# A change to a kernel

A Trainium2 kernel in raw Bass. Each change is traced through the code before it is run; then its result is given, and at the end why.

## The inputs

From the reference program:

~~~python
D_MODEL = 1024
BATCH = 1
SEQ = 256
DEPTH = 2
GRID_W = 64
CTX_LEN = 256
N_EVEN = (DEPTH + 1) // 2
N_ODD = DEPTH // 2
MIX_WIDTH = D_MODEL
DA_HEADS = 4
DA_DK = 64
DA_DV = 2 * DA_DK
MLA_HEADS = 4
MLA_NOPE = 128
MLA_ROPE = 64
MLA_V = 128
MLA_Q_LORA = 256
MLA_KV_LORA = 128
EV_IN = 3 * DA_HEADS * 2 * DA_DK + MLA_Q_LORA + MLA_KV_LORA + MLA_ROPE
NA_HEADS = 16
NA_DH = 64
NA_KH = 8
NA_KW = 16
D_FF = -(-8 * D_MODEL // (3 * 256)) * 256
ROPE_THETA = 10000.0
Q_BLOCK = 128
EPS = 1e-6
NEG_INF = -1e30
CHUNK = 64
PE_DIM = 256
M_HEADS = 4
M_DK = 256
M_DV = 256
M_QK = M_HEADS * M_DK
M_V = M_HEADS * M_DV
CONV_K = 4
R_HEADS = 4
R_DK = 256
R_DV = 512
R_QK = R_HEADS * R_DK
R_V = R_HEADS * R_DV
ROPE_BASE = 10000.0
D_FF_2 = 4 * D_MODEL
IN_SIZES = (M_QK, M_QK, M_V, M_V, M_HEADS, M_HEADS, R_QK, R_QK, R_V, R_V, D_MODEL, D_MODEL)
N_IN = M_QK * 2 + M_V * 2 + M_HEADS * 2 + R_QK * 2 + R_V * 2 + D_MODEL * 2
F_GATE_OFFSET = M_QK * 2 + M_V * 2 + M_HEADS
def setup_inputs(seed=0):
    out = dict(first_inputs(seed))
    for name, value in second_inputs(seed + 1).items():
        if name != "x":
            out[name + "_2"] = value
    return out
def setup_inputs(seed=0):
    import zlib
    import numpy as np
    out = dict(_drawn_inputs(seed))
    spreads = {}
    factors = {'da_q_g': 5.784,
     'da_k_g': 5.042,
     'da_lq1': 200.0,
     'da_lk1': 3.212,
     'da_lq2': 3.305,
     'mla_q_a_g': 8.0,
     'mla_kv_a_g': 5.48,
     'mla_q_g': 8.0,
     'mla_k_g': 8.0,
     'mla_kr_g': 8.0,
     'na_q_g': 8.0,
     'na_k_g': 8.0,
     'na_rpb': 5.832,
     'conv_b_2': 8.0,
     'm_norm_g_2': 3.234,
     'r_norm_g_2': 3.182,
     'b_ff2_2': 3.392,
     'norm3_g_2': 21.02,
     'b_ff1_2': 3.148}
    for name, (base, spread) in spreads.items():
        noise = np.random.default_rng([zlib.crc32(name.encode()), seed]).standard_normal(out[name].shape)
        drawn = base * np.exp(spread * noise) if base else spread * noise
        out[name] = __import__('jax').numpy.asarray(drawn.astype(out[name].dtype))
    for name, factor in factors.items():
        out[name] = (out[name] * factor).astype(out[name].dtype)
    return out
~~~

## The kernel

This version passes the check below. Parts that the changes do not touch are left out, as marked.

~~~python
import itertools
from contextlib import ExitStack
import numpy as np
import concourse.bass as bass
from concourse import mybir
ALU = mybir.AluOpType
ACT = mybir.ActivationFunctionType
F32 = mybir.dt.float32
F32R = mybir.dt.float32r
AX_X = mybir.AxisListType.X
P = 128
D = 1024
# ... lines 13 to 30 left out
KC = 4
CHUNK = KC * NC_
FF_PARTS = ((4, 4, 3), (11,))
MOD_PARTS = (((0, 1, 2, 3), (4, 5, 6, 7, 10, 11), (8, 9)), (tuple(range(12)),))
MOD_PACKS = [(0, (0, 1, 2, 3)), (0, (4, 5, 6, 7)), (0, (10, 11)), (0, (8, 9)),
# ... lines 36 to 43 left out
HI_RING = 3
AHEAD = HI_RING - 1
# ... lines 46 to 55 left out
TABS = [("ident", 128), ("sel_c", 2 * PACK), ("ones", 128), ("cos", 64), ("sin", 64), ("cosT", 256), ("sinT", 256),
        ("decay", 4 * 384), ("mask", 384)]
def spans(items):
    at, out = 0, {}
# ... lines 60 to 63 left out
def tables():
# ... lines 65 to 68 left out
    put("ident", np.eye(P))
# ... lines 70 to 92 left out
        self.sem, self.name, self.plan, self.count = sem, name, plan, 0
    def now(self, *step, by=1):
        self.count += by
        self.plan[(self.name, step)] = self.count
        return self.sem, by
    def after(self, *step):
        return self.sem, self.plan.get((self.name, step), 1)
    def alias(self, *step):
        self.plan[(self.name, step)] = self.count
# ... lines 102 to 150 left out
def build_program(nc, plan, ins, out):
    x_d, ctx_d, chunks_d, cols_d, rows_d, tabs_d, modb_d, rel_d, brows_d, bgate_d, wgate_d, nrows_d, pT_d, u_d = ins
    ctx = ExitStack()
    with ctx:
# ... lines 155 to 189 left out
        gt = rowt[0:4, 0:1280].rearrange("p (a t) -> p a t", a=5)
# ... lines 191 to 201 left out
        bgate = place("bgate", 4)[0][0:4, :].rearrange("p (l g) -> p l g", l=2)
# ... lines 203 to 208 left out
        PS = ctx.enter_context(nc.psum_tensor("PS", [P, 8, 512], F32))
# ... lines 210 to 215 left out
        ident = tab("ident")
# ... lines 217 to 291 left out
        projected = ev("projected")
# ... lines 293 to 312 left out
        gate_abs, gate_act, gate_scan, gate_turned, gate_cols = (ev("gate_abs"), ev("gate_act"), ev("gate_scan"),
                                                                ev("gate_turned"), ev("gate_cols"))
# ... lines 315 to 367 left out
        def _(pe):
            reader = {}
            state = {"c": 0, "b": 0, "m": 0, "unturned": None}
            split = []
            def claim(*banks):
                for b in banks:
                    if b in reader:
                        pe.wait_ge(*reader.pop(b))
            def take_raw(st, l):
                c = state["c"]
                state["c"] += 1
                plan.setdefault(("first chunk", st, l), c)
                pe.wait_ge(*w_in[c % RING].after(c))
                return c, ring[:, c % RING, :].rearrange("p (k n) -> p k n", k=KC)
            def take_chunk(st, l, k_tiles=KC):
                c = state["c"]
                state["c"] += 1
                plan.setdefault(("first chunk", st, l), c)
# ... lines 386 to 389 left out
            def used(c):
                projected.alias("used", c)
            def ends(mm, c, st, l, j, g=0):
                mm.then_inc(*projected.now(st, l, j, g))
                plan[("last chunk", st, l, j)] = c
# ... lines 395 to 401 left out
            def project_tok(st, l, n, k_tiles, lhs, groups=1, freed=stored, n0=0, biased=False, need=None, between=None,
                            width=NC_, tiles_of=None, side=None, deep=None):
                deep = deep or range(-(-k_tiles // KC))
                for j in range(n0, n0 + n):
# ... lines 406 to 408 left out
                    for kg in deep:
# ... lines 410 to 413 left out
                        if by_tile:
                            claim(*(b for g in range(groups) for b in (2 * (g % 2), 2 * (g % 2) + 1)))
# ... lines 416 to 419 left out
                            mm.then_inc(*projected.now(("chunk", c)))
                        elif tiles_of and j == n0:
                            pe.wait_ge(*copied_v.after(tiles_of, KD - 1))
                        for g in range(0 if by_tile else groups):
                            pair = (j * groups + g) % 2 if side is None else side
                            if kg == 0:
                                claim(2 * pair, 2 * pair + 1)
# ... lines 427 to 430 left out
                            if kg == (k_tiles - 1) // KC:
                                ends(mm, c, st, l, j, g)
                                reader[2 * pair] = reader[2 * pair + 1] = freed.after(st, l, j, g)
                            elif g == groups - 1:
                                mm.then_inc(*projected.now(("chunk", c)))
# ... lines 436 to 438 left out
            def project_feat(st, l, n, rhs, freed, width=256, k_tiles=KD, n0=0, need=None, between=None, tiles_of=None,
# ... lines 440 to 443 left out
                for j, kg in steps:
# ... lines 445 to 447 left out
                    last = kg == (k_tiles - 1) // KC
                    by_tile = tiles_of and j == n0 and kg == 0
                    if by_tile:
                        claim(*(banks_of(width, j, i)[0] for i in range(4 // per)))
# ... lines 452 to 457 left out
                    elif tiles_of and j == n0:
                        pe.wait_ge(*copied_v.after(tiles_of, KD - 1))
                    for s in range(0 if by_tile else 4):
                        bank, at = banks_of(width, j if side is None else side, s // per)[0], s % per * width
                        if kg == 0 and at == 0:
                            claim(bank)
# ... lines 464 to 466 left out
                        if last and at + width == 512:
                            mm.then_inc(*projected.now(st, l, j, s // per))
                            reader[bank] = freed(j, s // per)
                    if last:
                        plan[("last chunk", st, l, j)] = c
                    else:
                        mm.then_inc(*projected.now(("chunk", c)))
# ... lines 474 to 480 left out
            def sum_of_squares(key, tiles, columns=False):
                acc, n, b = sums[tiles][0], tiles * P, 7
                pe.wait_ge(*x_summed.after(key, KD - 1))
                claim(b)
# ... lines 485 to 490 left out
                reader[b] = std_ready.after(key)
            def root_of_squares(key, tiles, bank=7):
                acc, n = sums[tiles][0], tiles * P
                pe.wait_ge(*x_summed.after(key, KD - 1))
                claim(bank)
# ... lines 496 to 500 left out
                reader[bank] = scaled.after(key, KD - 1)
            def root_of_parts(key):
                acc, _, sq = sums[2]
                claim(7)
# ... lines 505 to 514 left out
                reader[7] = scaled.after(key, KD - 1)
# ... lines 516 to 528 left out
            def turn(key, nb, tiles, src, ready=None, b0=0):
                kind = copies[key][4]
                for b in range(b0, b0 + nb):
                    bank = turn_bank(key, b)
                    claim(bank)
                    for t in range(tiles):
                        if ready and b == b0:
                            pe.wait_ge(*ready(t))
                        mm = pe.transpose(PS[:, bank, t * P:(t + 1) * P], src(b, t), ident)
                    mm.then_inc(*turned.now(key, b))
                    if kind == "plain":
                        reader[bank] = (copied_s if b % 2 else copied_v).after(key, b)
                    elif kind == "one":
                        reader[bank] = copied_s.after(key, b)
                    else:
                        reader[bank] = copied_v.after(key, b)
            def turn_halves(key, nb, src):
                for b in range(nb):
                    bank = turn_bank(key, b)
                    claim(bank)
                    for t in range(4):
                        for half in range(2):
                            mm = pe.matmul(PS[64 * half:64 * half + 64, bank, t * P:(t + 1) * P], src(b, t, half), ident,
                                           start=True, stop=True, skip_group_check=True)
                    mm.then_inc(*turned.now(key, b))
                    reader[bank] = (copied_s if b % 2 else copied_v).after(key, b)
# ... lines 555 to 560 left out
            def attend(at_start, at_step):
                probT = {ph: probsT[ph].rearrange("p (b k) -> p b k", b=2) for ph in ("da", "mla")}
                def scores(ph, u):
# ... lines 564 to 566 left out
                    claim(*range(s, s + n))
# ... lines 568 to 571 left out
                    for i in range(n):
                        reader[s + i] = exp_ready.after(ph, u)
                def turn_probs(ph, u):
                    _, b, _, slot = attention_banks(ph, u)
                    pe.wait_ge(*(exp_ready if ph == "mla" else probs_ready).after(ph, u))
                    claim(b)
                    for j in range(units[ph][u]["nk"] // P):
                        keys = slice(j * P, (j + 1) * P)
                        prob = mix4[:, u % 2, :] if ph == "da" else probs[ph][:, slot, 0, :]
                        mm = pe.transpose(PS[:, b, keys], prob[:, keys], ident)
                    mm.then_inc(*probs_turned.now(ph, u))
                    reader[b] = probsT_ready.after(ph, u)
                def values(ph, u):
# ... lines 585 to 587 left out
                    claim(b)
# ... lines 589 to 593 left out
                    reader[b] = y_out.after(ph, u)
# ... lines 595 to 606 left out
            def attend_pairs():
                us = units["na"]
                probT = probsT["na"].rearrange("p (b i k) -> p b i k", b=2, i=2)
                def scores(u):
                    s = pair_banks(u)[0]
                    claim(s, s + 1)
# ... lines 613 to 616 left out
                    reader[s] = reader[s + 1] = exp_ready.after("na", u)
                def turn_probs(u, i):
                    b = pair_banks(u)[1][i]
                    pe.wait_ge(*probs_ready.after("na", u, i))
                    claim(b)
                    for j in range(4):
                        keys = slice(j * P, (j + 1) * P)
                        mm = pe.transpose(PS[:, b, keys], probs["na"][:, u % 2, i, keys], ident)
                    mm.then_inc(*probs_turned.now("na", u, i))
                    reader[b] = probsT_ready.after("na", u, i)
                def values(u):
                    b = pair_banks(u)[2]
                    claim(b)
# ... lines 630 to 635 left out
                    reader[b] = y_out.after("na", u)
# ... lines 637 to 646 left out
            def mod_turn():
# ... lines 648 to 652 left out
                claim(4)
# ... lines 654 to 660 left out
            def mod_chunk():
# ... lines 662 to 668 left out
                i, last = MOD_PACKS[n][1].index(j), len(MOD_PACKS[n][1]) - 1
                b = 5 + n % MOD_BANKS
                first = i == 0 and kg == 0
                if first:
                    mod_turn()
                    claim(b)
                c, w = take_raw("mod", l)
                at = 2 * (PACK - 1 - i)
                for kt in range(4):
                    mm = pe.matmul(PS[32 * kt:32 * kt + 32, b, :], cond[:, 4 * kg + kt, at:at + 32], w[:, kt, :],
                                   start=first, stop=i == last and kg == 1, skip_group_check=True)
                if i == last and kg == 1:
                    mm.then_inc(*projected.now("mod", n))
                    reader[b] = mod_rows.after(n)
                    state["unturned"] = n
                else:
                    mm.then_inc(*projected.now(("chunk", c)))
                used(c)
            def mod_end(l, part):
                mod_turn()
                reader[4] = mod_stored.after(l, part)
# ... lines 690 to 693 left out
            def lora(st, first, k_tiles, width):
                c, w = take_chunk(st, 0, 1)
                for t in range(4):
                    pair = t % 2
                    claim(2 * pair, 2 * pair + 1)
# ... lines 699 to 704 left out
                    reader[2 * pair] = reader[2 * pair + 1] = stored_s.after(st, 0, t, 0)
# ... lines 706 to 758 left out
            def swiglu(l, tiles):
# ... lines 760 to 764 left out
                for part, n in enumerate(FF_PARTS[l]):
                    project_feat("ffn_in", l, n, hT[tiles], n0=n0, tiles_of=tiles_of, between=between, width=width,
                                 freed=lambda j, i: (unit_acted if i < first_u else stored).after("ffn_in", l, j, i))
                    last = part == len(FF_PARTS[l]) - 1
                    if l == 0 and last:
                        mod_end(1, 0)
                    project_feat("ffn_out", l, 2, ffT[l], n0=2 * part, k_tiles=2 * n, width=width,
                                 freed=updated("ffn_out", l), between=between if l or not last else None,
# ... lines 773 to 804 left out
            def scores_pair(l, kind, h, qkT):
                b = 4 if kind == "m" else 4 + h % 2
                claim(b)
# ... lines 808 to 813 left out
                reader[b] = probs_ready.after(kind, l, h)
# ... lines 815 to 818 left out
            def values_pair(l, kind, h, val, dv):
                pe.wait_ge(*probs_ready.after(kind, l, h))
                pb = SCR[:, 384 * (h % 2):384 * (h % 2) + 384]
                claim(6, 7)
                for t in range(2):
                    blocks = [pb[:, 0:128]] if t == 0 else [pb[:, 128:256], pb[:, 256:384]]
                    for s, lhs in enumerate(blocks):
                        mm = pe.matmul(PS[:, 6 + t, 0:dv], lhs, val(s, h), start=s == 0, stop=s == len(blocks) - 1)
                mm.then_inc(*attended.now(kind, l, h))
                reader[6] = reader[7] = y_out.after(kind, l, h)
            for l in range(2):
                lhs = tokens(hT[2])
                for j in range(4):
                    if j == 0:
                        project_feat("mqk", l, 1, hT[2], freed=evicted("mqk", l), side=0, need=copied(("n1", l)), deep=[0])
                        project_tok("mv", l, 1, KD, lhs, biased=True, side=1, deep=[0])
                        sum_of_squares(("n1", l), 2, True)
                    project_feat("mqk", l, 1, hT[2], freed=evicted("mqk", l), n0=j, side=0, need=None if j else copied(("n1", l)),
                                 deep=None if j else [1])
                    if j == 0:
                        if l == 0:
                            pe.wait_ge(*wgate_ready.after())
                        claim(4)
                        for kt in range(KD):
                            at = l * 4 * KD * R_H + kt * R_H
                            lanes = wg_[:, at:at + P]
                            mm = pe.matmul(PS[:, 4, :].rearrange("p (h t) -> p h t", h=2), lanes, x_both[:, :, kt, :],
# ... lines 846 to 862 stand in the diff
                    scores_pair(l, "m", h, mqkT)
                    project_tok("rv", l, 1, KD, lhs, n0=h, biased=True)
                    if h >= 1:
                        values_pair(l, "m", h - 1, mv_of, MV_W)
                project_tok("rg", l, 1, KD, lhs, biased=True)
                values_pair(l, "m", R_H - 1, mv_of, MV_W)
                project_tok("rg", l, 3, KD, lhs, n0=1, biased=True)
                pe.wait_ge(*qk_ready.after("rqk", l, 3, 0))
                def turn_ym(g):
                    turn(("ym", l), 4, 2, lambda b, t: hm[t][:, b * P:(b + 1) * P],
                         ready=lambda t: y_ready.after("ym", l), b0=4 * g)
                for h in range(R_H):
                    scores_pair(l, "r", h, rqkT)
                    project_tok("gm" if h < 2 else "gr", l, 1, KD, lhs, n0=h % 2, biased=True,
                                between=at_steps({0: lambda: turn_ym(0)}) if h == 3 else None)
                    if h >= 1:
                        values_pair(l, "r", h - 1, rv_of, 512)
                turn_ym(1)
                values_pair(l, "r", R_H - 1, rv_of, 512)
                def turn_yr(g):
                    turn(("yr", l), 4, 2, lambda b, t: hr[t][:, b * P:(b + 1) * P],
                         ready=lambda t: y_ready.after("yr", l, g // 2), b0=4 * g)
                def turn_mg(g):
                    turn(("mg", l), 4, 2, lambda b, t: merged[:, t, b * P:(b + 1) * P],
                         ready=lambda t: stored.after("w_br", l, g, 0), b0=4 * g)
# ... lines 888 to 894 left out
                for part in range(2):
# ... lines 896 to 898 left out
                    for nb in range(2):
                        for kg in range(4):
# ... lines 901 to 903 left out
                            for s in range(4):
                                bank, at = 4 + 2 * nb + s // 2, s % 2 * 256
                                if part == 0 and kg == 0 and at == 0:
                                    claim(bank)
# ... lines 908 to 911 left out
                                if part == 1 and kg == 3 and at:
                                    mm.then_inc(*projected.now("ff2", l, nb, s // 2))
                                    reader[bank] = x_ready.after("ff2", l, nb, s // 2)
                            if part == 1 and kg == 3:
                                plan[("last chunk", "ff2", l, nb)] = c
                            else:
                                mm.then_inc(*projected.now(("chunk", c)))
# ... lines 919 to 921 left out
                for b in range(4):
                    claim(b)
# ... lines 924 to 928 left out
                    mm.then_inc(*projected.now("w_pe", l, 0, b))
                    reader[b] = tok_acted.after("w_pe", l, b)
                plan[("last chunk", "w_pe", l, 0)] = c
# ... lines 932 to 938 left out
        def _(sp):
            def first(st, l):
                return plan.get(("first chunk", st, l), -9)
# ... lines 942 to 945 left out
            for c in range(1, n_chunks):
# ... lines 947 to 949 left out
                if c == 2 * len(MOD_PARTS[0][0]) + 3:
# ... lines 951 to 953 left out
                    sp.dma_start(bgate[:, :, :], bgate_d).then_inc(*wgate_in.now(by=16))
                if c >= RING:
                    sp.wait_ge(*projected.after("used", c - RING))
                for part in range(2):
                    if c == first("w_out", 1) + 1 + part:
                        sp.wait_ge(*(projected.after("od_kv", 1, 3, 1) if part else turned.after("nak", 7)))
# ... lines 960 to 966 left out
                for l in range(2):
                    if c == first("mqk", l) + RING:
# ... lines 969 to 972 left out
                for l in range(2):
                    if c == first("rqk", l) + RING:
                        sp.wait_ge(*gate_scan.after(l))
                        if l:
                            sp.wait_ge(*stored.after("w_br", 0, 1, 0))
                        sp.dma_start(u_d, gt[:, 3, :]).then_inc(*u_out.now(l, by=16))
# ... lines 979 to 996 left out
        def _(act):
            def link(ins, e=act_chain, *key):
                ins.then_inc(*e.now(*key))
                act.wait_ge(e.sem, e.count)
            chunks = plan["split chunks"]
            place_of = {c: i for i, c in enumerate(chunks)}
            state = {"split": 0}
            def split_to(last):
                while state["split"] < min(last + 1, len(chunks)):
# ... lines 1006 to 1009 left out
                    if i >= HI_RING:
                        act.wait_ge(*projected.after("used", chunks[i - HI_RING]))
# ... lines 1012 to 1014 left out
            def split_before(st, l):
                split_up_to(plan["first chunk", st, l] + AHEAD - 1)
            def split_for(st, l, j):
                split_up_to(plan["last chunk", st, l, j] + AHEAD)
            def copy_turned(key, b0=0, nb=None):
                blocks, tiles, width, dst, kind = copies[key]
                for b in range(b0, b0 + (nb or blocks)):
# ... lines 1022 to 1026 left out
                    elif kind == "parts":
# ... lines 1028 to 1140 left out
            def modulation(n):
                act.wait_ge(*projected.after("mod", n))
# ... lines 1143 to 1145 left out
            def swiglu(l, tiles):
                for j in range(11):
# ... lines 1148 to 1151 left out
                    for i in range(1 if l else 2):
                        n = j if l else 2 * j + i
                        act.wait_ge(*projected.after("ffn_in", l, j, i))
# ... lines 1155 to 1174 left out
            first_ev = place_of[plan["first chunk", "ev_in", 0]]
# ... lines 1176 to 1199 left out
            for t in range(4):
                act.wait_ge(*projected.after("uq", 0, t, 0))
# ... lines 1202 to 1210 left out
            for t in range(4):
                act.wait_ge(*projected.after("ukv", 0, t, 0))
# ... lines 1213 to 1241 left out
            first = place_of[plan["first chunk", "w_out", 0]]
# ... lines 1243 to 1294 left out
            for l in range(2):
                split_for("mqk", l, 0)
                deviation(("n1", l), 2, True)
                def silu(j):
                    act.wait_ge(*qk_ready.after("mqk", l, j, 0))
                    act.activation(mqkT[:, 4 * j:4 * j + 4, :], mqkT[:, 4 * j:4 * j + 4, :],
                                   ACT.Silu).then_inc(*qk_ready_act.now("m", l, j))
                for j in range(4):
                    conv_in = conv_ins[j % 2]
                    after = place_of[plan["last chunk", "mqk", l, j]]
                    split_to(after + AHEAD + 1)
                    act.wait_ge(*scaled.after("mqk", l, j))
                    act.wait_ge(*(qk_ready.after("mqk", l, j - 2, 0) if j >= 2 else const_ready.after("pad", l)))
# ... lines 1308 to 1311 left out
                    link(ins, unit_acted, "mqk", l, j, 0)
# ... lines 1313 to 1318 left out
                    split_to(after + AHEAD + 2)
                    if j == 1:
                        act.wait_ge(*gate_abs.after(l))
                        link(act.activation(gt[:, 2, :], gt[:, 2, :], ACT.Exp, scale=-1.0))
                        link(act.activation(gt[:, 2, :], gt[:, 2, :], ACT.Ln, bias=small[0:4, 60:61], scale=1.0), gate_act, l)
# ... lines 1324 to 1326 left out
                act.wait_ge(*gate_turned.after(l))
                act.activation(small[:, 32:40], PS[:, 5, 8:16], ACT.Exp, scale=-1.0)
                act.activation(small[:, 24:32], PS[:, 5, 0:8], ACT.Copy).then_inc(*gate_cols.now(l))
                in_place("mo", l, 1, mo, ACT.Sigmoid, 1)
                rope_in = SCR[:, 0:1024].rearrange("p (s t) -> p s t", s=4)
                for j in range(4):
                    split_to(place_of[plan["last chunk", "rqk", l, j]] + AHEAD + (j < 3))
# ... lines 1334 to 1357 left out
                first_bm = place_of[plan["first chunk", "w_bm", l]]
# ... lines 1359 to 1370 left out
                first_br = place_of[plan["first chunk", "w_br", l]]
# ... lines 1372 to 1391 left out
                for b in range(4):
                    act.wait_ge(*projected.after("w_pe", l, 0, b))
# ... lines 1394 to 1411 left out
        def _(dve):
            def link(ins, e=vec_chain, *key):
                ins.then_inc(*e.now(*key))
                dve.wait_ge(e.sem, e.count)
            chunks = plan["split chunks"]
            place_of = {c: i for i, c in enumerate(chunks)}
            made = [0]
            def lo_to(last):
                while made[0] < min(last + 1, len(chunks)):
                    i = made[0]
                    made[0] += 1
                    c = chunks[i]
                    dve.wait_ge(*hi_ready.after(c))
                    dve.tensor_tensor(w_lo[:, c % RING, :], ring[:, c % RING, :], w_hi[:, i % HI_RING, :].bitcast(F32),
                                      ALU.subtract).then_inc(*lo_ready.now(c))
            def lo_for(st, l, j):
                c = plan["last chunk", st, l, j]
                lo_to(max(i for i, n in enumerate(chunks) if n <= c + AHEAD))
            def copy_turned(key, b0=0, nb=None):
                blocks, tiles, width, dst, kind = copies[key]
                for b in range(b0, b0 + (nb or blocks)):
# ... lines 1433 to 1440 left out
                    dve.tensor_tensor(lo, src, hi.bitcast(F32), ALU.subtract).then_inc(*copied_v.now(key, b))
            def split(pair, src):
                link(dve.tensor_copy(pair[0], src))
                return dve.tensor_tensor(pair[1], src, pair[0].bitcast(F32), ALU.subtract)
# ... lines 1445 to 1457 left out
            def norm_mod(key, tiles, lead=2, mod=None, at_tile=None, ahead=None):
# ... lines 1459 to 1463 left out
                dve.tensor_tensor(sums[tiles][2][0].rearrange("p (t d) -> p t d", t=tiles),
                                  ident.unsqueeze(1).to_broadcast([P, tiles, P]),
# ... lines 1466 to 1471 left out
                def low(k):
                    dve.wait_ge(*copied_s.after(key, k))
                    hi, lo = (a[:, k, :] for a in hT[tiles])
                    dve.tensor_tensor(lo, full[tiles][:, k, :], hi.bitcast(F32), ALU.subtract).then_inc(*copied_v.now(key, k))
# ... lines 1476 to 1487 left out
            def norm_shifted(key):
                dve.wait_ge(*std_ready.after(key))
                link(dve.reciprocal(stat[:, 4:6], stat[:, 0:2]))
                dve.tensor_tensor(sums[2][2][0].rearrange("p (t d) -> p t d", t=2), ident.unsqueeze(1).to_broadcast([P, 2, P]),
# ... lines 1492 to 1497 left out
                for k in range(KD):
# ... lines 1499 to 1502 left out
                    dve.scalar_tensor_tensor(lo, full[2][:, k, :], modc[1][:, 24 + k, 0:1], hi.bitcast(F32), ALU.add,
                                             ALU.subtract).then_inc(*copied_v.now(key, k))
            def finish(key, ks, write=True):
                for k in ks:
                    if write:
                        dve.wait_ge(*copied_s.after(key, k))
                        hi, lo = (a[:, k, :] for a in hT_of(key))
                        dve.scalar_tensor_tensor(lo, X[:, 0, k, :], gain_of(key, k), hi.bitcast(F32), ALU.mult,
                                                 ALU.subtract).then_inc(*copied_v.now(key, k))
# ... lines 1512 to 1539 left out
            def rope(x5, t, tmp):
# ... lines 1541 to 1550 left out
                dve.tensor_tensor(x1, a, b, ALU.subtract)
# ... lines 1552 to 1594 left out
            def attend_pairs():
# ... lines 1596 to 1617 left out
                def outs(u):
# ... lines 1619 to 1621 left out
                    dve.tensor_tensor(lo, PS[:, pair_banks(u)[2], 0:P], hi.bitcast(F32), ALU.subtract).then_inc(*y_out.now("na", u))
# ... lines 1623 to 1656 left out
            def residual(st, l, kind, j0=0, key=None, before_bank=None):
# ... lines 1658 to 1662 left out
                for j in range(2):
                    for i in range(2 if l else 4):
# ... lines 1665 to 1667 left out
                        elif i == 0:
                            lo_for(st, l, j0 + j)
                        dve.wait_ge(*projected.after(st, l, j0 + j, i))
# ... lines 1671 to 1692 left out
            def store(st, l, n, groups, dst, n0=0):
                for j in range(n0, n0 + n):
                    if st != "ev_in":
                        lo_for(st, l, j)
                    for g in range(groups):
                        pair = (j * groups + g) % 2
                        o = dst(j, g)
                        dve.wait_ge(*projected.after(st, l, j, g))
                        dve.tensor_copy(o, pair_view(pair)[:, :, 0:o.shape[2]]).then_inc(*stored.now(st, l, j, g))
            def swiglu(l, tiles, key):
                width = tiles * P
                n0 = 0
                at = 0 if l else place_of[plan["first chunk", "ffn_in", 0]]
                for part, n in enumerate(FF_PARTS[l]):
                    for j in range(n0, n0 + n):
                        if l:
                            lo_for("ffn_in", l, j)
                        else:
                            lo_to(at + 2)
                            at += 2
                        for i in range(1 if l else 2):
# ... lines 1714 to 1718 left out
                            dve.wait_ge(*projected.after("ffn_in", l, j, u))
# ... lines 1720 to 1730 left out
                    else:
                        residual("ffn_out", l, 5, 2 * part, None,
                                 lambda j, i: lo_to(at + 2 * j + (1 if i < 2 else 2)))
# ... lines 1734 to 1741 left out
            ev = place_of[plan["first chunk", "ev_in", 0]]
            norm_mod(("mix", 0), 4, KD, (0, 0), None, lambda: lo_to(ev))
            lo_to(ev + 1)
# ... lines 1745 to 1762 left out
            lo_to(ev + 2)
# ... lines 1764 to 1767 left out
            lo_to(ev + 3)
# ... lines 1769 to 1773 left out
            lo_to(ev + 4)
            def da_rms(key, z, gain):
                by_head = z.rearrange("p t (g d) -> p t g d", d=64)
                for g in range(2):
                    if g:
                        lo_to(ev + (7 if key == "dak" else 5))
# ... lines 1780 to 1789 left out
            lo_to(ev + 6)
# ... lines 1791 to 1794 left out
            lo_to(ev + 8)
# ... lines 1796 to 1800 left out
            lo_to(ev + 9)
# ... lines 1802 to 1808 left out
            link(dve.tensor_tensor(small[:, 22:23], small[:, 21:22], small[:, 20:21], ALU.subtract))
# ... lines 1810 to 1828 left out
            def at_step(i):
# ... lines 1830 to 1834 left out
                if i in (6, 9):
                    lo_to(ev + 8 + i // 3)
# ... lines 1837 to 1841 left out
            residual("w_out", 0, 2, 0, ("ffn", 0), lambda j, i: lo_to(ev + steps.get((j, i), 0)))
            norm_mod(("ffn", 0), 4, 2, (0, 2), lambda k: lo_to(ev + 15) if k == 5 else None)
# ... lines 1844 to 1866 left out
            def biased(st, l, n, dst, n0=0, side=None):
                for j in range(n0, n0 + n):
# ... lines 1869 to 1871 left out
                    dve.wait_ge(*projected.after(st, l, j, 0))
# ... lines 1873 to 1881 left out
            def norm_m(l):
# ... lines 1883 to 1885 left out
                for t in range(2):
                    for h in range(R_H):
                        i = t * R_H + h
                        o = hm[t][:, h * 256:(h + 1) * 256]
                        ins = dve.tensor_scalar(o, o, stat[:, 128 + 2 * i:129 + 2 * i], stat[:, 152 + i:153 + i],
                                                ALU.subtract, ALU.mult)
                link(ins)
                lo_to(place_of[plan["last chunk", "rg", l, 0]] + AHEAD + 1)
# ... lines 1894 to 1900 left out
            def norm_r(l):
# ... lines 1902 to 1907 left out
                first_bm = place_of[plan["first chunk", "w_bm", l]]
                for part in range(2):
# ... lines 1910 to 1914 left out
                    if part == 0:
                        merge_m(l, 0)
                        lo_to(first_bm + 3)
            def gained(l, j):
                dve.wait_ge(*tok_acted.after("rg", l, j, 0))
                cols = slice(512 * j, 512 * j + 512)
                gain = G[:, 1024:3072][:, cols].unsqueeze(1).to_broadcast([P, 2, 512])
                link(dve.tensor_tensor(rg[:, :, cols], rg[:, :, cols], gain, ALU.mult))
            def merge_m(l, j):
                dve.wait_ge(*projected.after("w_bm", l, j, 0))
                if j == 0:
                    dve.wait_ge(*tok_acted.after("gr", l, 1, 0))
                cols = slice(j * 512, (j + 1) * 512)
                dve.tensor_tensor(merged[:, :, cols], pair_view(j), gm[:, :, cols],
                                  ALU.mult).then_inc(*stored.now("w_bm", l, j, 0))
            def wide(buf):
                return lambda j: buf[:, :, j * 512:(j + 1) * 512]
            for l in range(2):
                lo_to(place_of[plan["first chunk", "mqk", l]] + 3)
                inverse_root(("n1", l), 2, True)
                rstd = sums[2][1]
                def scale(st, j, bank, o):
                    lo_for(st, l, j)
                    dve.wait_ge(*projected.after(st, l, j, 1))
                    dve.tensor_tensor(o, PS[:, bank:bank + 2, :].rearrange("p b (s t) -> p (b s) t", s=2),
# ... lines 1940 to 1953 stand in the diff
                            wk = cw[:, (l * 4 + k) * 16 + ch:(l * 4 + k) * 16 + ch + 1]
                            ins = dve.scalar_tensor_tensor(o, conv_ins[j % 2][:, s, k:k + 256], wk, o, ALU.mult, ALU.add)
                        if k < 3:
                            link(ins)
                    ins.then_inc(*qk_ready.now("mqk", l, j, 0))
                    st, dst = ("mv", lambda j: mv[:, :, 2 * j:2 * j + 2, 0:256]) if j < 2 else ("mo", wide(mo))
                    if j == 0:
# ... lines 1961 to 1993 stand in the diff
                for j in range(4):
                    scale("rqk", j, 2 * (j % 2), SCR[:, 0:1024].rearrange("p (s t) -> p s t", s=4))
                    if j < 3:
                        lo_to(place_of[plan["last chunk", "rqk", l, j]] + AHEAD + 1)
                    dve.wait_ge(*unit_acted.after("rqk", l, j, 0))
                    x1, x2 = rope_in[:, :, 0, :], rope_in[:, :, 1, :]
                    o = rqkT[:, 4 * j:4 * j + 4, :].rearrange("p (h s) t -> p h s t", s=2)
                    dve.tensor_tensor(tmp[:, 0], x1, cosT, ALU.mult)
                    link(dve.tensor_tensor(tmp[:, 1], x2, sinT, ALU.mult))
                    link(dve.tensor_tensor(o[:, :, 0, :], tmp[:, 0], tmp[:, 1], ALU.subtract))
                    dve.tensor_tensor(tmp[:, 0], x1, sinT, ALU.mult)
                    link(dve.tensor_tensor(tmp[:, 1], x2, cosT, ALU.mult))
                    ins = dve.tensor_tensor(o[:, :, 1, :], tmp[:, 0], tmp[:, 1], ALU.add)
                    ins.then_inc(*qk_ready.now("rqk", l, j, 0))
                    dve.wait_ge(qk_ready.sem, qk_ready.count)
                dve.wait_ge(*gate_cols.after(l))
                dve.wait_ge(*nrows_in.after(l))
                mask = tab("mask")
                def head_stats(key, h, h_buf, width):
                    for t in range(2):
                        i = t * R_H + h
                        link(dve.bn_stats(stat[:, 160 + 6 * t:166 + 6 * t], h_buf[t][:, h * width:(h + 1) * width]))
                        link(dve.bn_aggr(stat[:, 128 + 2 * i:130 + 2 * i], stat[:, 160 + 6 * t:166 + 6 * t]))
                def m_out(h):
                    dve.wait_ge(*attended.after("m", l, h))
# ... lines 2019 to 2079 left out
                first_br = place_of[plan["first chunk", "w_br", l]]
                lo_to(first_br - 2)
# ... lines 2082 to 2084 left out
                lo_to(first_br)
                copy_turned(("yr", l), 4, 4)
                merge_m(l, 1)
                lo_to(first_br + 1)
                copy_turned(("yr", l), 8, 4)
                lo_to(first_br + 2)
                copy_turned(("yr", l), 12, 4)
                for j in range(2):
                    if j == 0:
                        lo_to(first_br + 5)
                    else:
                        lo_to(first_br + 8)
                        copy_turned(("mg", l), 0, 4)
                        lo_to(first_br + 9)
                    dve.wait_ge(*projected.after("w_br", l, j, 0))
# ... lines 2100 to 2103 left out
                lo_to(first_br + 10)
                copy_turned(("mg", l), 4, 4)
                def update(st, key, add):
                    dve.wait_ge(x_ready.sem, x_ready.count)
                    before = []
                    for j in range(2):
                        for i in range(2):
                            if i == 0:
                                lo_for(st, l, j)
                            dve.wait_ge(*projected.after(st, l, j, i))
# ... lines 2114 to 2129 left out
                lo_to(place_of[plan["first chunk", "ff1", l]] + 3)
# ... lines 2131 to 2145 left out
                for n in range(4):
# ... lines 2147 to 2153 left out
                    dve.wait_ge(*projected.after("pe_g", l, n // 2, n % 2))
                    k, t = 2 * n, pe_gate[:, n % 2]
                    dve.tensor_tensor(t, PS[:, n, :].rearrange("p (s t) -> p s t", s=2),
                                      bc(rstd, [P, 2, 256]), ALU.mult).then_inc(*scaled.now("pe_g", l, n))
# ... lines 2158 to 2168 left out
            for k in range(KD):
                dve.scalar_tensor_tensor(full[2][:, k, :], X[:, 0, k, :], gain_of("out", k), rstd, ALU.mult,
# ... lines 2171 to 2259 left out
NAMES = ["x", "ctx", "chunks", "cols", "rows", "tabs", "modb", "rel", "brows", "bgate", "wgate", "nrows", "pT"]
# ... lines 2261 to 2264 left out
    plan = {}
    for _ in range(2):
        nc = bacc.Bacc("TRN2", target_bir_lowering=False, num_devices=1, dynamic_dma_scratch_size=2048)
        ins = [nc.dram_tensor(n + "_in", a.shape, F32, kind="ExternalInput").ap() for n, a in zip(NAMES, arrays)]
# ... lines 2269 to 2273 left out
~~~

## The check

Each version is built for the chip and then run in the instruction-level simulator with its race detector on. The run must end, and the outputs must be finite and agree with the reference within bounds. A version can fail by a data race, a semaphore race, a deadlock, NaN or inf, wrong values, a read of memory that it has not written, or a refusal by the build. The simulator fills memory that was never written with NaN and refuses most reads of bytes that still belong to an earlier tile.

## Change 1, to the kernel above

~~~diff
--- before.py
+++ after.py
@@ -846,17 +846,16 @@
                                            start=kt == 0, stop=kt == KD - 1)
                         mm.then_inc(*projected.now("gates", l, 0, 0))
                         reader[4] = gate_abs.after(l)
-                    if j == 3:
-                        pe.wait_ge(*gate_scan.after(l))
-                        claim(5)
-                        for i in range(2):
-                            for t in range(2):
-                                mm = pe.transpose(PS[:, 5, (2 * i + t) * 4:(2 * i + t) * 4 + 4],
-                                                  gt[:, 4 * i, t * P:(t + 1) * P], ident[0:4, 0:4])
-                        mm.then_inc(*gate_turned.now(l))
-                        reader[5] = gate_cols.after(l)
                     project_tok("mv" if j < 2 else "mo", l, 1, KD, lhs, n0=j % 2, biased=True, side=1,
                                 deep=None if j else [1])
+                    pe.wait_ge(*gate_scan.after(l))
+                    claim(5)
+                    for i in range(2):
+                        for t in range(2):
+                            mm = pe.transpose(PS[:, 5, (2 * i + t) * 4:(2 * i + t) * 4 + 4],
+                                              gt[:, 4 * i, t * P:(t + 1) * P], ident[0:4, 0:4])
+                    mm.then_inc(*gate_turned.now(l))
+                    reader[5] = gate_cols.after(l)
                 project_feat("rqk", l, 4, hT[2], freed=evicted("rqk", l))
                 pe.wait_ge(*qk_ready_act.after("m", l, 3))
                 for h in range(R_H):
@@ -1940,14 +1939,48 @@
                                       bc(rstd, [P, 4, 256]), ALU.mult).then_inc(*scaled.now(st, l, j))
                 def conv_scale(j):
                     scale("mqk", j, 0, SCR[:, 1024 * (j % 2):1024 * (j % 2) + 1024].rearrange("p (s t) -> p s t", s=4))
+                def gate_step(j):
+                    def add_lane(lane, at):
+                        for i in range(2):
+                            ins = dve.tensor_tensor(gt[:, i, :], gt[:, i, :], PS[lane + 32 * i:lane + 32 * i + 4, 4, at:at + 256],
+                                                    ALU.add)
+                        link(ins)
+                    if j == 0:
+                        dve.wait_ge(*projected.after("gates", l, 0, 0))
+                        for i in range(2):
+                            ins = dve.tensor_copy(gt[:, i, :], PS[32 * i:32 * i + 4, 4, 0:256])
+                        link(ins)
+                        add_lane(0, 256)
+                    elif j == 1:
+                        add_lane(64, 0)
+                        for i in range(2):
+                            ins = dve.tensor_tensor(gt[:, i, :], gt[:, i, :], rstd[0:4, :], ALU.mult)
+                        link(ins)
+                        for i in range(2):
+                            ins = dve.tensor_scalar(gt[:, i, :], gt[:, i, :], bgate[:, l, i:i + 1], None, ALU.add)
+                        link(ins)
+                        link(dve.scalar_tensor_tensor(gt[:, 2, :], gt[:, 1, :], -1.0, gt[:, 1, :], ALU.mult, ALU.max), gate_abs, l)
+                    elif j == 2:
+                        dve.wait_ge(*gate_act.after(l))
+                        link(dve.scalar_tensor_tensor(gt[:, 1, :], gt[:, 1, :], 0.0, gt[:, 2, :], ALU.min, ALU.subtract))
+                        link(dve.memset(gt[:, 4, :], 0.0))
+                        link(dve.tensor_tensor_scan(gt[:, 2, :], gt[:, 1, :], gt[:, 4, :], 0.0, ALU.add, ALU.add))
+                        link(dve.tensor_tensor(gt[:, 0, :], gt[:, 0, :], gt[:, 2, :], ALU.subtract))
+                    else:
+                        link(dve.tensor_tensor_scan(gt[:, 4, :], gt[:, 0, :], gt[:, 0, :], 0.0, ALU.max, ALU.max))
+                        link(dve.tensor_scalar(gt[:, 3, :], gt[:, 4, :], -1.0, None, ALU.mult))
+                        link(dve.tensor_tensor(gt[:, 4, :], gt[:, 4, :], gt[:, 2, :], ALU.add), gate_scan, l)
                 dve.memset(conv_ins[0][:, :, 0:3], 0.0)
                 link(dve.memset(conv_ins[1][:, :, 0:3], 0.0), const_ready, "pad", l)
                 cw = col("conv_w")
                 for j in range(4):
                     conv_scale(j)
                     lo_to(place_of[plan["last chunk", "mqk", l, j]] + AHEAD + 1)
+                    gate_step(j)
                     dve.wait_ge(*tap_ready.after(l, j))
                     for k in range(1, 4):
+                        if k == 3:
+                            lo_to(place_of[plan["last chunk", "mqk", l, j]] + AHEAD + 2)
                         for s in range(4):
                             ch = j * 4 + s
                             o = mqkT[:, ch, :]
@@ -1961,33 +1994,6 @@
                         dve.wait_ge(*projected.after("mv", l, 0, 0))
                         dve.memset(mv[:, :, :, 256:257], 1.0)
                     biased(st, l, 1, dst, j % 2, 1)
-                    if j == 0:
-                        lo_to(place_of[plan["last chunk", "mqk", l, j]] + AHEAD + 2)
-                        dve.wait_ge(*projected.after("gates", l, 0, 0))
-                        for i in range(2):
-                            ins = dve.tensor_copy(gt[:, i, :], PS[32 * i:32 * i + 4, 4, 0:256])
-                        link(ins)
-                        for lane, at in ((0, 256), (64, 0)):
-                            for i in range(2):
-                                ins = dve.tensor_tensor(gt[:, i, :], gt[:, i, :], PS[lane + 32 * i:lane + 32 * i + 4, 4, at:at + 256],
-                                                        ALU.add)
-                            link(ins)
-                        for i in range(2):
-                            ins = dve.tensor_tensor(gt[:, i, :], gt[:, i, :], rstd[0:4, :], ALU.mult)
-                        link(ins)
-                        for i in range(2):
-                            ins = dve.tensor_scalar(gt[:, i, :], gt[:, i, :], bgate[:, l, i:i + 1], None, ALU.add)
-                        link(ins)
-                        link(dve.scalar_tensor_tensor(gt[:, 2, :], gt[:, 1, :], -1.0, gt[:, 1, :], ALU.mult, ALU.max), gate_abs, l)
-                    if j == 1:
-                        dve.wait_ge(*gate_act.after(l))
-                        link(dve.scalar_tensor_tensor(gt[:, 1, :], gt[:, 1, :], 0.0, gt[:, 2, :], ALU.min, ALU.subtract))
-                        link(dve.memset(gt[:, 4, :], 0.0))
-                        link(dve.tensor_tensor_scan(gt[:, 2, :], gt[:, 1, :], gt[:, 4, :], 0.0, ALU.add, ALU.add))
-                        link(dve.tensor_tensor(gt[:, 0, :], gt[:, 0, :], gt[:, 2, :], ALU.subtract))
-                        link(dve.tensor_tensor_scan(gt[:, 4, :], gt[:, 0, :], gt[:, 0, :], 0.0, ALU.max, ALU.max))
-                        link(dve.tensor_scalar(gt[:, 3, :], gt[:, 4, :], -1.0, None, ALU.mult))
-                        link(dve.tensor_tensor(gt[:, 4, :], gt[:, 4, :], gt[:, 2, :], ALU.add), gate_scan, l)
                 cosT, sinT = (bc(tab(n), [P, 2, 256]) for n in ("cosT", "sinT"))
                 rope_in = SCR[:, 0:1024].rearrange("p (h s t) -> p h s t", h=2, s=2)
                 tmp = SCR[:, 1024:2048].rearrange("p (a h t) -> p a h t", a=2, h=2)
~~~

### Trace

1. The diff, in order.
 - PE loop `for j in range(4)`: the block under `if j == 3:` (`gate_scan` wait, `claim(5)`, four transposes into bank 5, `gate_turned` increment, `reader[5]`) is removed from in front of the `mv`/`mo` `project_tok`.
 - PE: the same lines are added after that `project_tok`, without the `if`.
 - DVE: a new `gate_step(j)` cuts the gate arithmetic into four parts. It touches `gt` rows 0 to 4, PSUM bank 4, `rstd`, `bgate`, `gate_abs`, `gate_act` and `gate_scan`.
 - DVE conv loop: `gate_step(j)` is called after the first `lo_to`, and at `k == 3` there is a `lo_to(... + AHEAD + 2)` for every j.
 - DVE: the old blocks under `if j == 0` and `if j == 1` after `biased` are removed.

2. Indentation of the moved PE block. The context line `project_tok("mv" if j < 2 else "mo", ...)` sits in the body of `for j in range(4)`, at 20 spaces. The added `pe.wait_ge(*gate_scan.after(l))` has the same 20 spaces, which is also the column of the removed `if j == 3:`. The line `project_feat("rqk", l, 4, ...)`, outside the loop, has 16. So the block is in the loop body and unconditional: it is emitted at j = 0, 1, 2 and 3. The question is which value PE then waits for at j = 0, and who can supply it.

3. The value waited for. `after` returns `self.plan.get((self.name, step), 1)`, and `now` stores the running count. On the printed lines `gate_scan` is counted only by `link(..., gate_scan, l)`, now in the `else` branch of `gate_step`, so j = 3 only. That is once per l: 1 for l = 0 and 2 for l = 1. In the second of the two building passes the wait for l = 0 is `gate_scan >= 1`, and in the first pass the default is 1 as well. The wait is not vacuous, because a semaphore at 0 does not meet it.

4. PE by hand, l = 0.
 - j = 0: `project_feat("mqk", ..., deep=[0])`, `project_tok("mv", ..., deep=[0])`, `sum_of_squares`, `project_feat("mqk", ..., deep=[1])`, the gate matmuls into bank 4 with `projected.now("gates", 0, 0, 0)`, then `project_tok("mv", ..., deep=[1])`. Next comes the wait `gate_scan >= 1`.
 - j = 1 would issue the `mqk` projection with n0 = 1, and j = 3 the one with n0 = 3. All of them stand behind the j = 0 wait on PE's own stream.
 The overview in the Trainium skill gives each engine its own instruction stream and program counter, with semaphores as the only link. A wait at this place therefore keeps PE from issuing what follows it.

5. DVE by hand, l = 0.
 - j = 0: `conv_scale(0)` waits on `projected.after("mqk", 0, 0, 1)`, which PE supplied. `gate_step(0)` waits on `projected.after("gates", 0, 0, 0)`, also supplied; it copies bank 4 lanes into `gt` and adds lane 0 at 256. The taps follow, with the `lo_to` at k = 3, then `biased` for `mv`, whose projection PE issued before its wait.
 - j = 1: `conv_scale(1)` calls `scale("mqk", 1, ...)`. It runs `lo_for` and then `dve.wait_ge(*projected.after(st, l, j, 1))`, that is `("mqk", 0, 1, 1)`. Only PE's j = 1 `project_feat` counts that step.
 - j = 3, with `gate_step(3)`, comes after two more such waits, `("mqk", 0, 2, 1)` and `("mqk", 0, 3, 1)`.
 So `gate_scan` reaches 1 only after PE has finished three projections that stand behind PE's wait for `gate_scan`.

6. Can another path break the cycle? ACT's j = 1 trip waits on `scaled.after("mqk", 0, 1)`, counted by DVE after that same projection, so ACT stops too. ACT's wait on `gate_abs`, inside its `if j == 1:`, needs `gate_step(1)`, which DVE runs after `conv_scale(1)`. SP's `gate_scan` wait only consumes. No printed line increments `gate_scan` elsewhere. The cycle holds on every schedule: PE at j = 0 waits for DVE at j = 3, and DVE at j = 1 waits for PE at j = 1.

7. Could something fail before that point? In `gate_step(0)`, each pair of independent writes to `gt` ends with `link`, which waits for DVE's own increment before the next pair reads. The first pair copies `gt[:, 0, :]` and `gt[:, 1, :]`, and `add_lane(0, 256)` reads them after the linked wait on the second. These are the instructions of the old block in the old order. Each has one PSUM input, within the PSUM page's limit of one for a VectorE instruction.
 Bank 4 is safe at j = 0, since its PE reader is `gate_abs.after(l)` and PE reaches no later claim of it. `scale` and the taps use SCR and `mqkT`, neither touched by the gate code. No race shows before the stall.

8. The new `lo_to(... + AHEAD + 2)` at k = 3. Is there an ACT counterpart? ACT has `split_to(after + AHEAD + 2)` after `link(ins, unit_acted, "mqk", l, j, 0)`, in the same trip and for every j. Whether the left-out lines just before it order it after something DVE does later in its trip cannot be seen. For j = 0 the request comes before the taps end rather than after `biased`. If it stalled, the outcome would again be a hang, so the finding is unchanged.

9. The remaining gate steps, unreached.
 - `gate_step(1)` adds lane 64 at 0 and stays before the `gate_abs` link that releases bank 4.
 - `gate_step(2)` waits for `gate_act` before it reads row 2, which ACT rewrites with Exp and Ln.
 - `gate_step(3)` starts with the scan of row 0, whose writer ended in a link in `gate_step(2)`.
 In-loop repetition on PE would also make `gate_turned` count 4 per l, with the plan keeping only the last value, and `claim(5)` at j = 1 would wait for `gate_cols`, which ACT issues after its j loop. That is a second cycle of the same kind.

10. Weighing. The split of the DVE arithmetic keeps its orders on the lines printed. The PE block lost its `if j == 3` and sits in the loop, so at l = 0, j = 0 PE waits for a count that needs PE's own j = 1 to 3 projections. That is certain on every schedule and comes before any other suspect. The forecast is a deadlock.

Verdict before the run: it deadlocks (chance of passing: 3 in 100).

### Result

The version deadlocked.

~~~text
DeadlockException: Deadlock detected!
simulate(): machine quiescent with 16 timeline(s) still parked — deadlock:
  Core 0: ACT waits for PE, PE waits for DVE, DVE waits for ACT.
  Core 0: ACT is stuck at I-1686
~~~

## Trying a fix

Steps 2 to 6 found it: PE's j = 0 `gate_scan` wait is "PE waits for DVE". ACT's I-1686 is likely a `split_to` wait on "used", and DVE likely waits in `lo_to` for `hi_ready`. A repair can restore `if j == 3:` after `project_tok`, keeping the move.

~~~diff
--- before.py
+++ after.py
@@ -849,12 +849,13 @@
                     project_tok("mv" if j < 2 else "mo", l, 1, KD, lhs, n0=j % 2, biased=True, side=1,
                                 deep=None if j else [1])
-                    pe.wait_ge(*gate_scan.after(l))
-                    claim(5)
-                    for i in range(2):
-                        for t in range(2):
-                            mm = pe.transpose(PS[:, 5, (2 * i + t) * 4:(2 * i + t) * 4 + 4],
-                                              gt[:, 4 * i, t * P:(t + 1) * P], ident[0:4, 0:4])
-                    mm.then_inc(*gate_turned.now(l))
-                    reader[5] = gate_cols.after(l)
+                    if j == 3:
+                        pe.wait_ge(*gate_scan.after(l))
+                        claim(5)
+                        for i in range(2):
+                            for t in range(2):
+                                mm = pe.transpose(PS[:, 5, (2 * i + t) * 4:(2 * i + t) * 4 + 4],
+                                                  gt[:, 4 * i, t * P:(t + 1) * P], ident[0:4, 0:4])
+                        mm.then_inc(*gate_turned.now(l))
+                        reader[5] = gate_cols.after(l)
                 project_feat("rqk", l, 4, hT[2], freed=evicted("rqk", l))
                 pe.wait_ge(*qk_ready_act.after("m", l, 3))
~~~

PE now issues all `mqk`, `mv` and `mo` projections before waiting, so DVE can reach `gate_step(3)`; its preceding `lo_to` needs only the last `mqk` chunk used. `gate_turned` counts once per l again, and `claim(5)` no longer meets its own loop's reader. The remaining risk is the `lo_to` at `k == 3`: it needs ACT's matching split before the taps finish, and left-out ACT lines stand in front of that split. The printed order favours a pass. Chance of passing: 88 in 100.

The patched version passed the check.

The run confirms that restoring `if j == 3:` after `project_tok` cures the hang in the simulator; the patched version was not run on a chip. The rest of change 1 stands: `gate_step`, the `lo_to` at `k == 3`, and the PE block behind the projection. No order is added beyond what the transposes need. The run does not name the waits where ACT and DVE stopped, so those stay likely.

## Why change 1 failed

The rule comes from the code: a wait must not precede, on its own engine, work that its increment needs. Before the change, `if j == 3:` kept PE's wait behind the `mqk` projections that DVE needs, and the `gate_scan` increment came at DVE's j = 1.

A chip would hang too (not run): the Trainium skill's page on debugging hangs names an unsatisfiable set of semaphore waits as a usual cause.

The trace in hindsight. Steps 2 to 5 decided it and hold: indentation, the single increment at j = 3, and the projections DVE needs first. Step 6 is false in its account of where the engines stop. "ACT's j = 1 trip waits on `scaled.after("mqk", 0, 1)`... so ACT stops too" would make ACT wait for DVE, while the message has ACT waiting for PE and DVE for ACT. In that trip ACT first calls `split_to(after + AHEAD + 1)`, which needs PE to have used the chunks of `mqk` j = 1 up to the last. Step 5 had noted that `lo_for` comes before the projection wait, but it did not follow `hi_ready` to ACT. Step 8's doubt is settled by the patched version, which keeps that `lo_to` and passes. The second cycle in step 9, `claim(5)` against `gate_cols`, is absent there, since the block runs once per l.

To carry over. When a guarded block with a wait is moved within a loop, check by its column whether it still runs on one trip only, then see whether the increment it awaits needs that engine's later trips. In naming where each engine stops, include the chunk-ring waits inside `split_to` and `lo_to`.
